# A change to a kernel

A Trainium2 kernel in raw Bass. Each change is traced through the code before it is run; then its result is given, and at the end why.

## The inputs

From the reference program:

~~~python
D_MODEL = 1024
BATCH = 1
SEQ = 512
DEPTH = 1
CHUNK = 64
EPS = 1e-6
ATT_HEADS = 16
ATT_KV_HEADS = 2
HEAD_DIM = 64
ATT_GROUP = ATT_HEADS // ATT_KV_HEADS
ATT_WIDTH = ATT_HEADS * HEAD_DIM
KV_WIDTH = ATT_KV_HEADS * HEAD_DIM
WINDOW = 128
WINDOW_CHUNKS = WINDOW // CHUNK
KEY_BLOCK = (WINDOW_CHUNKS + 1) * CHUNK
ROPE_DIM = HEAD_DIM // 4
ROPE_THETA = 500000.0
SG_BLOCK = 128
SG_GROUPS = 8
SG_WIDTH = 1024
SG_GROUP_WIDTH = SG_WIDTH // SG_GROUPS
N_BRANCHES = 2
IN_SIZES = [ATT_WIDTH, KV_WIDTH, KV_WIDTH, ATT_WIDTH,
            SG_WIDTH, SG_WIDTH, SG_WIDTH,
            N_BRANCHES * D_MODEL]
IN_WIDTH = int(sum(IN_SIZES))
IN_SPLITS = [int(s) for s in np.cumsum(IN_SIZES)[:-1]]
N_META = 16
D_MIX = D_MODEL
D_POOL = D_MIX // 4
POOL_WINDOWS = (2, 4, 8, 16)
POOL_GROUPS = len(POOL_WINDOWS)
POOL_GW = D_POOL // POOL_GROUPS
D_CONV = D_MIX // 4
CONV_K = 31
D_RNN = D_MIX - D_POOL - D_CONV
RG_HEADS = 8
RG_HD = D_RNN // RG_HEADS
RG_CONV_K = 4
RG_C = 8.0
def setup_inputs(seed=0):
    out = dict(first_inputs(seed))
    for name, value in second_inputs(seed + 1).items():
        if name != "x":
            out[name + "_2"] = value
    return out
def setup_inputs(seed=0):
    import zlib
    import numpy as np
    out = dict(_drawn_inputs(seed))
    spreads = {}
    factors = {'b_merge': 23.925,
     'att_sinks': 48.332,
     'sg_ln_g': 8.0,
     'sg_ln_b': 40.453,
     'convb_dw_b_2': 5.869,
     'convb_ln_g_2': 3.67,
     'convb_ln_b_2': 8.0,
     'rg_b_a_2': 62.499,
     'rg_b_x_2': 42.084,
     'sg_b': 3.02}
    for name, (base, spread) in spreads.items():
        noise = np.random.default_rng([zlib.crc32(name.encode()), seed]).standard_normal(out[name].shape)
        drawn = base * np.exp(spread * noise) if base else spread * noise
        out[name] = __import__('jax').numpy.asarray(drawn.astype(out[name].dtype))
    for name, factor in factors.items():
        out[name] = (out[name] * factor).astype(out[name].dtype)
    return out
~~~

## The kernel

This version passes the check below. Parts that the changes do not touch are left out, as marked.

~~~python
import concourse.bass as bass
from concourse import mybir
from contextlib import ExitStack
F32 = mybir.dt.float32
R32 = mybir.dt.float32r
ALU = mybir.AluOpType
ACT = mybir.ActivationFunctionType
AX = mybir.AxisListType
D = 1024
S = 512
NM = 16
SM = S + NM
EPS = 1e-6
KINDS = ("_high", "_low", "_inverse", "_turned", "_products")
class Book:
    def __init__(self, new_sem):
        self.new_sem, self.sems, self.count, self.value = new_sem, {}, {}, {}
    def restart(self):
        self.count = dict.fromkeys(self.count, 0)
    def kind(self, name):
        return next(("all" + k for k in KINDS if name.endswith(k)), name)
    def done(self, name, key=None, by=1):
        kind = self.kind(name)
        if kind not in self.sems:
            self.sems[kind] = self.new_sem("s_" + kind)
        self.count[kind] = self.count.get(kind, 0) + by
        self.value[name, key] = self.count[kind]
        return self.sems[kind], by
class Waits:
    def __init__(self, engine, book):
        self.engine, self.book, self.passed = engine, book, {}
    def wait_ge(self, name, key=None):
        kind = self.book.kind(name)
        value = self.book.value[name, key] if key is not None else self.book.count[kind]
        if self.passed.get(kind, 0) < value:
            self.passed[kind] = value
            self.engine.wait_ge(self.book.sems[kind], value)
class CountOnly:
    def nothing(self, *a, **k):
        return self
# ... lines 41 to 44 left out
    def wait_ge(self, name, key=None):
        pass
def weight_blocks():
    blocks, tiles = [], []
    def cols(nm, r0, c0, n, kk=8, per=2):
# ... lines 50 to 79 left out
        tiles.extend((None, (i, n, h)) for n in range(7) for h in range(2))
    return blocks, tiles
J_Q, J_ZA, J_U, J_V, J_GATE, J_GS, J_SGO, J_WO = 2, 10, 18, 34, 42, 58, 66, 74
J_IN2, J_CG, J_OUT2, J_UP = 82, 92, 96, 104
GATE2, VALUE2, CX2, POOL2 = (82, 86), (83, 87), (84, 85, 88, 89), (90, 91)
ROTATING = (1, 2, 0, 3)
UP_BANKS = (4, 5, 0, 1, 2, 3, 4, 5), (6, 7, 0, 1, 2, 3, 4, 5)
MLP_ORDER = (4, 5, 6, 7, 0, 1, 2, 3)
SWAPPED = [8 + i if i < 8 else i - 8 if i < 16 else i for i in range(32)]
TAPS = 22
P11, P_7, P_5, P12, P_6, P_3, P_4 = range(7)
LOW_BY_DVE = ((P_7, 1), (P12, 1), (P_3, 1))
def build(nc, t):
    with ExitStack() as ctx:
        def sb(name, shape, dt=F32):
            return ctx.enter_context(nc.sbuf_tensor(name, shape, dt))
        b = Book(lambda name: ctx.enter_context(nc.semaphore(name)))
        Fm = sb("Fm", [128, 4, 4224])
        Hl = sb("Hl", [128, 8, 512], R32)
        Ah = sb("Ah", [128, 4224], R32)
        Al = sb("Al", [128, 4224], R32)
        raw = sb("raw", [128, 2, 8, 256])
        whi = sb("whi", [128, 3, 8, 128], R32)
        wlo = sb("wlo", [128, 3, 8, 128], R32)
        P = sb("P", [128, 2048])
# ... lines 105 to 111 left out
        with ExitStack() as first:
            Hh = first.enter_context(nc.sbuf_tensor("Hh", [128, 8, 512], R32))
            M = first.enter_context(nc.sbuf_tensor("M", [128, 5120], R32))
            Vt = first.enter_context(nc.sbuf_tensor("Vt", [128, 4, 2, 128], R32))
        X = sb("X", [128, 8, 512])
        w12_w22 = sb("w12_w22", [128, 3072])
        x_part = sb("x_part", [128, 2048], R32)
        x_sum_7 = sb("x_sum_7", [128, 1024])
        ps = ctx.enter_context(nc.psum_tensor("ps", [128, 8, 512], F32))
        def f(ap):
            return ap.bitcast(F32)
        F1, F2, F3, F4 = (Fm[:, i, 0:4096].rearrange("p (k n) -> p k n", k=8) for i in range(4))
        F1f, F2f, F3f, F4f = (Fm[:, i, 0:4096] for i in range(4))
        A8h = Ah[:, 0:4096].rearrange("p (k n) -> p k n", k=8)
        A8l = Al[:, 0:4096].rearrange("p (k n) -> p k n", k=8)
        AMh = Ah[:, :].rearrange("p (k n) -> p k n", k=8)
# ... lines 128 to 142 left out
        RB = Rb[:, 0:512]
# ... lines 144 to 161 left out
        def q_at(part):
            return qs[part].rearrange("p (j n e c) -> p j n e c", j=4, n=8, e=2)
# ... lines 164 to 199 left out
        cg = A14[:, 4264:6312].rearrange("p (c n) -> p c n", c=4)
        sgt = A14[:, 6312:7368].rearrange("p (c n) -> p c n", c=2)
        cv = A14[:, 7368:8392].rearrange("p (c n) -> p c n", c=2)
        B4 = Fm[:, 3, :]
        xc = B4[:, 0:2112].rearrange("p (c n) -> p c n", c=4)
        w_set = [[B4[:, 2112 + 528 * i:2640 + 528 * i] for i in range(3)],
                 [B4[:, 3696:4224], P[:, 0:528], P[:, 528:1056]]]
# ... lines 207 to 211 left out
        def at_cg(c):
            return ps[:, c, :] if c < 3 else cg[:, c]
        tmpf = tmp[:].rearrange("p i n -> p (i n)")
        ones_r, sums_h, sums_l = Ah[:, 4096:4224], x_part[:, 0:512], x_part[:, 512:1024]
        OT, Z = (F.rearrange("p (t c) -> p t c", t=4) for F in (F1f, F3f))
        Hl_flat = Hl[:].rearrange("p k n -> p (k n)")
        by4 = lambda ap: ap.rearrange("p (k n) -> p k n", k=4)
        by2 = lambda ap: ap.rearrange("p (k n) -> p k n", k=2)
# ... lines 220 to 226 left out
        acc = [by2(F4f[:, 1024 * i:1024 * i + 1024]) for i in range(4)]
        acc_of = {P11: 0, P_7: 1, P_5: 2, P_6: 3}
# ... lines 229 to 231 left out
        blocks, tiles = weight_blocks()
        n_tiles = len(tiles)
        def raw_block(blk):
            _, _, _, kk, per = blocks[blk]
            return raw[:, blk % 2].rearrange("p k n -> p (k n)")[:, 0:1024 * per].rearrange("p (k n) -> p k n", k=kk)
        def quarter(q, r, h):
            return by2(quarters[q, r][:, 1024 * h:1024 * h + 1024])
        def raw_tile(j):
            blk, i = tiles[j]
            if blk is None:
                _, n, h = i
                if n == P_7:
                    return w_sum3[h]
                return quarter(*{P11: (0, 0), P12: (1, 0), P_3: (1, 1)}.get(n, (0, 1)), h)
            n = 1024 // blocks[blk][3]
            return raw_block(blk)[:, :, n * i:n * i + n]
        def tile_rows(j):
            return 2 if tiles[j][0] is None else blocks[tiles[j][0]][3]
        def w_tile(w, j):
            return w[:, j % 3].rearrange("p k n -> p (k n)").rearrange("p (k n) -> p k n", k=tile_rows(j))
        def w_hi(j):
            return w_tile(whi, j)
        def w_lo(j):
            return w_tile(wlo, j)
        def low_ready(j):
            return ("w_low" if tiles[j][0] is None and tiles[j][1][1:] in LOW_BY_DVE else "lo"), j
        def last_tile(blk):
            return max(j for j in range(n_tiles) if tiles[j][0] == blk)
        def pair_banks(j):
            return (0, 1) if (j - J_IN2) % 2 == 0 else (2, 3)
        def up_tile(part, n):
            return J_UP + 22 * part + n
        def down_tile(part, n, h):
            return J_UP + 22 * part + 8 + 2 * n + h
        def down_bank(n, r):
            return 2 * (n % 4) + r
        def x_half(rows, features):
            return X[:, 4 * features:4 * features + 4, 256 * rows:256 * rows + 256]
        def x_operand(n):
            return {P11: x_half(0, 0), P_7: x_sum7, P12: x_half(0, 1), P_4: x_half(1, 1)}.get(n, x_sum)
        def x_slot(part, n):
            return x_parts[(7 * part + n) % 3]
        def y_half(rows, cols):
            return OT[:, 2 * rows:2 * rows + 2, 512 * cols:512 * cols + 512]
        def slot(u):
            return tmp[:, u % 7, 0:512]
        U_Q, U_ZA, U_PV, U_GATE, U_GS, U_SGO, U_META = 2, 10, 18, 34, 42, 50, 58
# ... lines 279 to 294 left out
                    w.wait_ge("lo", last_tile(blk - 2))
# ... lines 296 to 404 left out
        def tensor_program(e, w):
            def product(j, groups, xh, xl, x_ready, ks=range(8), free=(), start=True, stop=True, tail=0, between={}):
                w.wait_ge("hi", j)
                kk = blocks[tiles[j][0]][3]
                ks = list(ks)
                order = []
                for part in (ks[:len(ks) - tail], ks[len(ks) - tail:]):
                    order += [(k, w_hi, x) for k in part for x in (xh, xl)] + [(k, w_lo, xh) for k in part]
                for g, banks in enumerate(groups):
                    for ev in free[g:g + 1]:
                        w.wait_ge(*ev)
                    for n, (k, of, x) in enumerate(order):
                        if (g, n) in between:
                            between[g, n]()
                        w.wait_ge(*x_ready(k))
                        if of is w_lo:
                            w.wait_ge("lo", j)
                        for bk, c0, c1 in banks:
                            mm = e.matmul(ps[:, bk, 0:c1 - c0], of(j)[:, k % kk, 128 * g:128 * g + 128], x[:, k, c0:c1],
                                          start=(start and n == 0), stop=(stop and n == len(order) - 1))
                    mm.then_inc(*b.done("products", (j, g)))
# ... lines 426 to 735 left out
            def mlp_sums():
                w.wait_ge("mlp_ones", 0)
                w.wait_ge("mlp_sums_low", 0)
                for n, x in enumerate((sums_h, sums_l)):
                    mm = e.matmul(ps[:, 6, :], ones_r, x, start=(n == 0), stop=(n == 1))
                mm.then_inc(*b.done("mlp_row_sums", 0))
            def residual(n):
                bk = 7 - n % 2
                if n > 1:
                    w.wait_ge("residual_set", n - 2)
                elif n == 1:
                    w.wait_ge("mlp_mean", 0)
                w.wait_ge("x1_late", n)
                for i in range(4):
                    mm = e.transpose(ps[:, bk, 128 * i:128 * i + 128], F3[:, n, 128 * i:128 * i + 128], ident[:])
                mm.then_inc(*b.done("residual_turned", n))
            def down(part, n):
                xh, xl = x_slot(part, n)
                w.wait_ge("a_high", (part, n))
                for h in range(2):
                    j = down_tile(part, n, h)
                    w.wait_ge("hi", j)
                    ks = (2 * h, 2 * h + 1)
                    for low in range(2):
                        for r in range(2):
                            if h == 0 and low == 0:
                                w.wait_ge(*down_free(part, n, r))
                            for k, x in ([(k, xh) for k in ks] if low else [(k, x) for x in (xh, xl) for k in ks]):
                                if x is xl:
                                    w.wait_ge("a_low", (part, n))
                                if low:
                                    w.wait_ge(*low_ready(j))
                                of = w_lo if low else w_hi
                                mm = e.matmul(ps[:, down_bank(n, r), :], x[:, k, 128 * r:128 * r + 128], of(j)[:, k % 2],
                                              start=(h == 0 and low == 0 and k == 0 and x is xh), stop=(h == 1 and low == 1 and k == 3))
                            if low and (h or r):
                                mm.then_inc(*b.done("products", (j, r)))
            def down_free(part, n, r):
                if n >= 4:
                    return "down_out", (part, n - 4, r)
                if part == 0 and n == 3:
                    return "residual_set", 7
                return "drained", up_tile(part, (2, 4, 6, 0)[n] + r)
            for part in range(4):
                for n in range(8):
                    j = up_tile(part, n)
                    bk = UP_BANKS[min(part, 1)][n]
                    if part:
                        free = [("down_out", (part - 1, 3 + n // 2, n % 2))]
                    else:
                        free = [("drained", j - 6)] if n >= 6 else [("x1_late", bk)] if bk < 4 else [("conv_low", bk - 4)]
                    product(j, [[(bk, 0, 512)]], A8h, A8l, lambda k: ("u3_low", k), MLP_ORDER, free=free)
                    if part == 0 and n == 2:
                        mlp_sums()
                    if part == 0 and 3 <= n < 7:
# ... lines 791 to 794 left out
            xh, xl = x_slot(3, P_4)
            w.wait_ge("a_low", (3, P_4))
            order = [(k, w_hi, x) for k in range(4) for x in (xh, xl)] + [(k, w_lo, xh) for k in range(4)]
            for r, c0, c1, bk in ((0, 0, 512, 4), (1, 0, 256, 5), (1, 256, 512, 6)):
                if bk == 6:
                    w.wait_ge("down_out", (3, 3, 0))
                else:
                    w.wait_ge(*down_free(3, P_4, r))
                for m, (k, of, x) in enumerate(order):
                    j = down_tile(3, P_4, k // 2)
                    w.wait_ge("hi", j)
                    if of is w_lo:
                        w.wait_ge(*low_ready(j))
                    mm = e.matmul(ps[:, bk, 0:c1 - c0], x[:, k, 128 * r:128 * r + 128], of(j)[:, k % 2, c0:c1],
                                  start=(m == 0), stop=(m == 11))
                mm.then_inc(*b.done("last_products", (2 + r, c0 // 256)))
        def scalar_program(e, w):
            def copy(out, src, scale=1.0):
                return e.activation(out, src, ACT.Copy, scale=scale)
            def cast(j):
                blk, i = tiles[j]
                if blk is not None:
                    w.wait_ge(f"raw_in{blk % 2}", blk)
                else:
                    part, n, h = i
                    if n in (P11, P12, P_3):
                        w.wait_ge(f"quarter{int(n != P11)}{int(n == P_3)}_in", part)
                    else:
                        w.wait_ge({P_7: "w_sum7", P_5: "w_sum5", P_6: "w_sum6", P_4: "w_sum4"}[n], (part, h))
                if j >= 3:
                    w.wait_ge("products", (j - 3, 1 if tiles[j - 3][0] is None else {8: 0, 4: 1, 2: 3}[tile_rows(j - 3)]))
                copy(w_hi(j), raw_tile(j)).then_inc(*b.done("hi", j))
            def x_high(k):
                w.wait_ge("gn_set", 0)
                w.wait_ge("x_turned", k)
                copy(Hh[:, k], ps[:, 4 + k % 4, :], g_n[:, k:k + 1]).then_inc(*b.done("x_high", k))
            def first_high(i):
                w.wait_ge("first_in1", 0)
                copy(whi[:, i, 4:8], raw_block(0)[:, 4:8, 128 * i:128 * i + 128]).then_inc(*b.done("hi", i))
            def identity(key):
                copy(id_r, ident[:]).then_inc(*b.done("id_set", key))
# ... lines 836 to 1223 left out
            def residual(n):
                w.wait_ge("x1_late", 3)
                w.wait_ge("residual_turned", n)
                src = ps[:, 7 - n % 2, :].rearrange("p (t c) -> p t c", t=4)
                copy(OT[:, :, 128 * n:128 * n + 128], src).then_inc(*b.done("residual_set", n))
            def a_high(part, n):
                if n in (P11, P12, P_4):
                    w.wait_ge("act_set", (part, 3 if n == P11 else 7))
                else:
                    w.wait_ge("x_sum", (part, n))
                if (part, n) > (0, 2):
                    before = 7 * part + n - 3
                    w.wait_ge("products", (down_tile(before // 7, before % 7, 1), 1))
                else:
                    w.wait_ge("products", (J_UP - 1, 3))
                copy(x_slot(part, n)[0], x_operand(n)).then_inc(*b.done("a_high", (part, n)))
            cast(106)
            w.wait_ge("products", (J_UP - 1, 3))
            copy(ones_r, ones[:]).then_inc(*b.done("mlp_ones", 0))
            for n in range(4):
# ... lines 1244 to 1249 left out
            cast(108)
            w.wait_ge("mlp_inverse", 0)
            e.activation(RB, RB, ACT.Sqrt).then_inc(*b.done("mlp_factor", 0))
            for n in range(3, 7):
                cast(up_tile(0, n) + 2)
                residual(2 * n - 6)
                residual(2 * n - 5)
                if n > 4:
                    a_high(0, n - 5)
            cast(up_tile(0, 7) + 2)
            for part in range(4):
                if part:
                    for n in range(8):
                        cast(up_tile(part, n) + 2)
                        if n in (5, 6):
                            a_high(part, n - 5)
                for i in range(14):
                    if part < 3 or i < 12:
                        cast(down_tile(part, 0, i) + 2)
                    for n in {1: (P_5,), 2: (P12,), 4: (P_6,), 8: (P_3,), 9: (P_4,)}.get(i, ()):
                        a_high(part, n)
            def square(r, c0, n, o, total):
                return e.activation(F2f[:, o:o + n], OT[:, r, c0:c0 + n], ACT.Square, accum_out=total)
# ... lines 1273 to 1283 left out
            for r in range(4):
                w.wait_ge(*(("down_out", (3, P12, r)) if r < 2 else ("y22_set", 0)))
                square(r, 512 * (r // 2), 512, 512 * r, ssq[:, 2 * r:2 * r + 1]).then_inc(*b.done("first_square", r))
            for r in range(2):
# ... lines 1288 to 1297 left out
        def vector_program(e, w):
            def step():
                return b.done("vector_step")
            def low(out, src, high):
                return e.tensor_tensor(out, src, f(high), ALU.subtract)
            def scaled(out, bk, R, j):
                e.tensor_tensor(out, ps[:, bk, :], R, ALU.mult).then_inc(*b.done("drained", j))
# ... lines 1305 to 1642 left out
                e.tensor_tensor(F3[:, n], ps[:, ROTATING[n % 4], :], F4[:, n], ALU.add).then_inc(*b.done("drained", j))
# ... lines 1644 to 1687 left out
                e.tensor_tensor(half(out), ps[:, b0:b1 + 1, 0:264], half(Rb[:]), ALU.mult).then_inc(*b.done("drained", j))
# ... lines 1689 to 1762 left out
                e.tensor_tensor(at_cg(c), ps[:, c, :], Rb[:, 16:SM], ALU.mult).then_inc(*b.done("drained", j))
# ... lines 1764 to 1888 left out
                e.tensor_tensor(F3[:, m], ps[:, m % 4, :], F3[:, m], ALU.add).then_inc(*b.done("x1_late", m))
            def u3_low(m):
                w.wait_ge("u3_high", m)
                e.scalar_tensor_tensor(A8l[:, m], F3[:, m], g_u[:, m:m + 1], f(A8h[:, m]), ALU.mult,
                                       ALU.subtract).then_inc(*b.done("u3_low", m))
            for m in (4, 0):
                x1_late(m)
# ... lines 1896 to 1909 left out
            w.wait_ge("mlp_row_sums", 0)
            e.tensor_scalar(RB, ps[:, 6, :], 1.0 / D, EPS, ALU.mult, ALU.add).then_inc(*b.done("mlp_mean", 0))
            w.wait_ge("mlp_mean", 0)
            e.reciprocal(RB, RB).then_inc(*b.done("mlp_inverse", 0))
            def act(part, n):
                j, y = up_tile(part, n), X[:, n]
                if n == 0:
                    w.wait_ge(*(("a_low", (part - 1, P_4)) if part else ("products", (J_UP - 1, 3))))
                w.wait_ge("products", (j, 0))
                w.wait_ge("mlp_factor", 0)
                scaled(y, UP_BANKS[min(part, 1)][n], RB, j)
                w.wait_ge("drained", j)
                e.scalar_tensor_tensor(y, y, 0.0, y, ALU.max, ALU.mult).then_inc(*b.done("act_set", (part, n)))
            def x_sums(part, n):
                one, other, old = {P_7: (x_half(1, 0), x_half(0, 0), None), P_5: (x_half(1, 0), x_half(1, 1), None),
                                   P_6: (x_half(0, 0), x_sum, P_5), P_3: (x_half(0, 1), x_sum, P_6)}[n]
                w.wait_ge("act_set", (part, 3 if n == P_7 else 7))
                if old is not None:
                    w.wait_ge("a_low", (part, old))
                elif part:
                    w.wait_ge("a_low", (part - 1, P_3))
                e.tensor_tensor(x_operand(n), one, other, ALU.subtract).then_inc(*b.done("x_sum", (part, n)))
            def a_low(part, n):
                w.wait_ge("a_high", (part, n))
                low(x_slot(part, n)[1], x_operand(n), x_slot(part, n)[0]).then_inc(*b.done("a_low", (part, n)))
            def w_sum(part, n, h):
                out = w_sum3[h] if n == P_7 else quarter(0, 1, h)
                if n == P_7:
                    w.wait_ge("quarter01_in", part)
                    w.wait_ge("quarter11_in", part)
                    if part:
                        w.wait_ge(*low_ready(down_tile(part - 1, P_7, h)))
                elif n == P_5:
                    w.wait_ge("w_sum7", (part, h))
                    w.wait_ge("quarter00_in", part)
                else:
                    w.wait_ge("quarter10_in", part)
                    w.wait_ge(*low_ready(down_tile(part, P_5 if n == P_6 else P_6, h)))
                other = {P_7: (1, 1), P_5: (0, 0), P_6: (1, 1), P_4: (1, 0)}[n]
                name = {P_7: "w_sum7", P_5: "w_sum5", P_6: "w_sum6", P_4: "w_sum4"}[n]
                e.tensor_tensor(out, quarter(0, 1, h), quarter(*other, h), ALU.add).then_inc(*b.done(name, (part, h)))
            def w_low(part, n, h):
                j = down_tile(part, n, h)
                w.wait_ge("hi", j)
                low(w_lo(j), raw_tile(j), w_hi(j)).then_inc(*b.done("w_low", j))
            def add(y, x, op=ALU.add):
                e.tensor_tensor(y, y, x, op).then_inc(*step())
                w.wait_ge("vector_step")
            def out(part, n):
                for r in range(2):
                    bank = ps[:, down_bank(n, r), :]
                    y = (acc[acc_of[n]][:, r] if n in acc_of else
                         y_half(0, 0)[:, r] if n == P12 else y_half(0, 1)[:, r] if n == P_3 else y_half(1, 0)[:, r])
                    w.wait_ge("products", (down_tile(part, n, 1), r))
                    signal = b.done("down_out", (part, n, r))
                    if n in acc_of and part == 0:
                        e.tensor_copy(y, bank).then_inc(*signal)
                    else:
                        if n not in acc_of and part == 0:
                            w.wait_ge("residual_set", 7)
                        elif part:
                            w.wait_ge("down_out", (part - 1, n, r))
                        e.tensor_tensor(y, bank, y, ALU.add).then_inc(*signal)
            def last_out(n):
                for r in range(2):
                    bank = ps[:, down_bank(n, r), :]
                    w.wait_ge("products", (down_tile(3, n, 1), r))
                    signal = b.done("down_out", (3, n, r))
                    if n == P_6:
                        w.wait_ge("down_out", (3, P11, r))
                        e.tensor_tensor(acc[3][:, r], bank, acc[0][:, r], ALU.subtract).then_inc(*signal)
                        continue
                    if n in (P11, P12):
                        y, y2 = y_half(0, 0)[:, r], None
                    else:
                        y, y2 = y_half(1, 1)[:, r], y_half(1, 0)[:, r] if n == P_7 else y_half(0, 1)[:, r]
                    w.wait_ge("vector_step")
                    e.tensor_tensor(y, y, bank, ALU.add).then_inc(*(signal if n == P12 else step()))
                    if n == P11:
                        e.tensor_copy(acc[0][:, r], bank).then_inc(*signal)
                    elif n != P12:
                        e.tensor_tensor(y2, y2, bank, ALU.subtract if n == P_7 else ALU.add).then_inc(*signal)
            def spread_sums():
                add(acc[3], acc[0], ALU.subtract)
                add(y_half(0, 0), acc[0])
                add(acc[2], acc[3])
                add(y_half(0, 1), acc[2])
                add(y_half(1, 1), acc[2])
                add(y_half(1, 1), acc[1])
                add(y_half(1, 0), acc[1], ALU.subtract)
                add(y_half(1, 0), acc[3], ALU.subtract)
            for part in range(4):
                last = part == 3
                if part:
                    out(part - 1, P_4)
                for n in range(4):
                    act(part, n)
                x_sums(part, P_7)
                act(part, 4)
                a_low(part, P11)
                w_sum(part, P_7, 0)
                act(part, 5)
                a_low(part, P_7)
                w_sum(part, P_7, 1)
                act(part, 6)
                if last:
                    spread_sums()
                w_sum(part, P_5, 0)
                w_sum(part, P_5, 1)
                act(part, 7)
                x_sums(part, P_5)
                a_low(part, P_5)
                w_low(part, P_7, 1)
                last_out(P11) if last else out(part, P11)
                a_low(part, P12)
                x_sums(part, P_6)
                last_out(P_7) if last else out(part, P_7)
                w_sum(part, P_6, 0)
                w_sum(part, P_6, 1)
                a_low(part, P_6)
                w_low(part, P12, 1)
                last_out(P_5) if last else out(part, P_5)
                x_sums(part, P_3)
                last_out(P12) if last else out(part, P12)
                a_low(part, P_3)
                w_sum(part, P_4, 0)
                w_low(part, P_3, 1)
                if not last:
                    out(part, P_6)
                    w_sum(part, P_4, 1)
                    a_low(part, P_4)
                    out(part, P_3)
            w_sum(3, P_4, 1)
            last_out(P_6)
            a_low(3, P_4)
            def times_g(r, c0, n, name, key):
                e.tensor_tensor(Z[:, r, c0:c0 + n], OT[:, r, c0:c0 + n], gl[:, c0:c0 + n], ALU.mult).then_inc(
                    *b.done(name, key))
            def first_mean(r):
                w.wait_ge("first_square", r)
                e.tensor_scalar(v4[:, r:r + 1], ssq[:, 2 * r:2 * r + 1], 1.0 / D, EPS, ALU.mult, ALU.add).then_inc(
                    *b.done("first_mean", r))
            def last_add(r, i, bk, c0, n):
                y = OT[:, r, c0:c0 + n]
                w.wait_ge(*(("products", (down_tile(3, P_3, 1), r)) if r < 2 else ("last_products", (r, i))))
                e.tensor_tensor(y, ps[:, bk, 0:n], y, ALU.add).then_inc(*b.done("last_added", (r, i)))
                w.wait_ge("last_added", (r, i))
                times_g(r, c0, n, "last_times", r if (r, i) != (3, 0) else (r, i))
            def last_mean(r, i):
                so_far, mean = v4[:, r:r + 1], v4[:, 4 + r:5 + r]
                last = r < 3 or i == 1
                total = R3[:, 0:1] if i else ssq[:, 2 * r + 1:2 * r + 2]
                w.wait_ge("last_square", (r, i))
                w.wait_ge(*(("vector_step",) if i else ("first_mean", r)))
                e.scalar_tensor_tensor(mean if last else so_far, total, 1.0 / D, so_far, ALU.mult, ALU.add).then_inc(
                    *step())
                if last:
                    w.wait_ge("vector_step")
                    e.reciprocal(mean, mean).then_inc(*b.done("final_inverse", r))
            def scale_left(r):
                cut = 512 if r < 3 else 640
                w.wait_ge("final_factor", r)
                w.wait_ge("first_times", r)
                w.wait_ge("last_times", r)
                e.tensor_scalar(Z[:, r, 0:cut], Z[:, r, 0:cut], R4[:, r:r + 1], None, ALU.mult).then_inc(
                    *b.done("scaled_left", r))
            w.wait_ge("down_out", (3, P_6, 1))
            add(y_half(0, 1), acc[3])
            w.wait_ge("final_g_in", 0)
            for r in range(2):
                times_g(r, 0, 512, "first_times", r)
            e.tensor_tensor(y_half(1, 1), y_half(1, 1), acc[3], ALU.add).then_inc(*b.done("y22_set", 0))
            add(y_half(1, 0), acc[3], ALU.subtract)
            w.wait_ge("y22_set", 0)
            for r in range(2, 4):
                times_g(r, 512, 512, "first_times", r)
            for r in range(2):
                last_add(r, 0, down_bank(P_3, r), 512, 512)
            for r in range(4):
                first_mean(r)
            for r in range(2):
                last_mean(r, 0)
            for r in range(2):
                scale_left(r)
            last_add(2, 0, 4, 0, 512)
            last_mean(2, 0)
            scale_left(2)
            last_add(3, 0, 5, 0, 256)
            last_mean(3, 0)
            last_add(3, 1, 6, 256, 256)
            last_mean(3, 1)
            scale_left(3)
        def gpsimd_program(e, w):
            def first_low(i, h):
                w.wait_ge(*(("hi", i) if h else ("first_hi_v", i)))
                for part in range(2 * h, 2 * h + 2):
                    k = slice(2 * part, 2 * part + 2)
                    ins = e.tensor_tensor(wlo[:, i, k], raw_block(0)[:, k, 128 * i:128 * i + 128], f(whi[:, i, k]),
                                          ALU.subtract)
                    ins.then_inc(*b.done("lo", ("first", i, part)))
                if h:
                    b.value["lo", i] = b.count["lo"]
            def low(j):
                kk = tile_rows(j)
                n = 1024 // kk
                if low_ready(j)[0] != "lo":
                    return
                w.wait_ge("hi", j)
                for part in range(4):
                    cut = ((slice(part * kk // 4, (part + 1) * kk // 4), slice(None)) if kk >= 4
                           else (slice(None), slice(part * n // 4, (part + 1) * n // 4)))
                    ins = e.tensor_tensor(w_lo(j)[:, *cut], raw_tile(j)[:, *cut], f(w_hi(j))[:, *cut], ALU.subtract)
                ins.then_inc(*b.done("lo", j))
# ... lines 2123 to 2208 left out
_INS = ["x", "norm_g", "w_in", "b_merge", "att_sinks", "sg_w", "sg_b", "sg_ln_g", "sg_ln_b", "w_att_out", "w_sg_out",
# ... lines 2210 to 2228 left out
def kernel(**inputs):
# ... lines 2230 to 2237 left out
    for name, a in named.items():
        a = _np.ascontiguousarray(a)
        arrays[f"in_{name}"] = a
        t[name] = nc.dram_tensor(f"in_{name}", a.shape, _mybir.dt.from_np(a.dtype), kind="ExternalInput").ap()
    t["out"] = nc.dram_tensor("out_0", (1, S, D), _mybir.dt.float32, kind="ExternalOutput").ap()
# ... lines 2243 to 2246 left out
~~~

## The check

Each version is built for the chip and then run in the instruction-level simulator with its race detector on. The run must end, and the outputs must be finite and agree with the reference within bounds. A version can fail by a data race, a semaphore race, a deadlock, NaN or inf, wrong values, a read of memory that it has not written, or a refusal by the build. The simulator fills memory that was never written with NaN and refuses most reads of bytes that still belong to an earlier tile. The race detector takes semaphore waits and drains, with what follows from them, as order. Queue order serves between TensorE's matmuls and transposes, except in the row-tile case below; on another engine it does not order a compute instruction's write after an earlier compute instruction's read, whatever the distance. It also counts as data races, when nothing orders them, two engines on one PSUM bank and 32-partition quadrant, reads included; two matmuls from different row tiles of one tiling mode into one bank and quadrant; and two Pool instructions in which different Q7 cores both read or both write the same 16 partitions, the cores being counted from each operand's start partition. A wait on an engine's compute instruction covers its earlier compute instructions. Most reads of SBUF or PSUM bytes last written under another tensor's name are refused, padding included.

## Change 1, to the kernel above

~~~diff
--- before.py
+++ after.py
@@ -83,18 +83,16 @@
 J_IN2, J_CG, J_OUT2, J_UP = 82, 92, 96, 104
 GATE2, VALUE2, CX2, POOL2 = (82, 86), (83, 87), (84, 85, 88, 89), (90, 91)
 ROTATING = (1, 2, 0, 3)
-UP_BANKS = (4, 5, 0, 1, 2, 3, 4, 5), (6, 7, 0, 1, 2, 3, 4, 5)
 MLP_ORDER = (4, 5, 6, 7, 0, 1, 2, 3)
 SWAPPED = [8 + i if i < 8 else i - 8 if i < 16 else i for i in range(32)]
 TAPS = 22
 P11, P_7, P_5, P12, P_6, P_3, P_4 = range(7)
-LOW_BY_DVE = ((P_7, 1), (P12, 1), (P_3, 1))
 def build(nc, t):
     with ExitStack() as ctx:
         def sb(name, shape, dt=F32):
             return ctx.enter_context(nc.sbuf_tensor(name, shape, dt))
         b = Book(lambda name: ctx.enter_context(nc.semaphore(name)))
-        Fm = sb("Fm", [128, 4, 4224])
+        Fm = sb("Fm", [128, 3, 4224])
         Hl = sb("Hl", [128, 8, 512], R32)
         Ah = sb("Ah", [128, 4224], R32)
         Al = sb("Al", [128, 4224], R32)
@@ -113,15 +111,17 @@
             Hh = first.enter_context(nc.sbuf_tensor("Hh", [128, 8, 512], R32))
             M = first.enter_context(nc.sbuf_tensor("M", [128, 5120], R32))
             Vt = first.enter_context(nc.sbuf_tensor("Vt", [128, 4, 2, 128], R32))
+            F3f = first.enter_context(nc.sbuf_tensor("F3", [128, 4096], F32))[:]
         X = sb("X", [128, 8, 512])
         w12_w22 = sb("w12_w22", [128, 3072])
         x_part = sb("x_part", [128, 2048], R32)
         x_sum_7 = sb("x_sum_7", [128, 1024])
+        w_more = sb("w_more", [128, 2, 2, 1024], R32)
         ps = ctx.enter_context(nc.psum_tensor("ps", [128, 8, 512], F32))
         def f(ap):
             return ap.bitcast(F32)
-        F1, F2, F3, F4 = (Fm[:, i, 0:4096].rearrange("p (k n) -> p k n", k=8) for i in range(4))
-        F1f, F2f, F3f, F4f = (Fm[:, i, 0:4096] for i in range(4))
+        F1f, F2f, F4f = (Fm[:, i, 0:4096] for i in range(3))
+        F1, F2, F3, F4 = (F.rearrange("p (k n) -> p k n", k=8) for F in (F1f, F2f, F3f, F4f))
         A8h = Ah[:, 0:4096].rearrange("p (k n) -> p k n", k=8)
         A8l = Al[:, 0:4096].rearrange("p (k n) -> p k n", k=8)
         AMh = Ah[:, :].rearrange("p (k n) -> p k n", k=8)
@@ -200,7 +200,7 @@
         cg = A14[:, 4264:6312].rearrange("p (c n) -> p c n", c=4)
         sgt = A14[:, 6312:7368].rearrange("p (c n) -> p c n", c=2)
         cv = A14[:, 7368:8392].rearrange("p (c n) -> p c n", c=2)
-        B4 = Fm[:, 3, :]
+        B4 = Fm[:, 2, :]
         xc = B4[:, 0:2112].rearrange("p (c n) -> p c n", c=4)
         w_set = [[B4[:, 2112 + 528 * i:2640 + 528 * i] for i in range(3)],
                  [B4[:, 3696:4224], P[:, 0:528], P[:, 528:1056]]]
@@ -213,7 +213,7 @@
             return ps[:, c, :] if c < 3 else cg[:, c]
         tmpf = tmp[:].rearrange("p i n -> p (i n)")
         ones_r, sums_h, sums_l = Ah[:, 4096:4224], x_part[:, 0:512], x_part[:, 512:1024]
-        OT, Z = (F.rearrange("p (t c) -> p t c", t=4) for F in (F1f, F3f))
+        OT, Z = (F.rearrange("p (t c) -> p t c", t=4) for F in (F1f, X[:].rearrange("p k n -> p (k n)")))
         Hl_flat = Hl[:].rearrange("p k n -> p (k n)")
         by4 = lambda ap: ap.rearrange("p (k n) -> p k n", k=4)
         by2 = lambda ap: ap.rearrange("p (k n) -> p k n", k=2)
@@ -247,14 +247,18 @@
             return raw_block(blk)[:, :, n * i:n * i + n]
         def tile_rows(j):
             return 2 if tiles[j][0] is None else blocks[tiles[j][0]][3]
-        def w_tile(w, j):
-            return w[:, j % 3].rearrange("p k n -> p (k n)").rearrange("p (k n) -> p k n", k=tile_rows(j))
+        def w_place(part, j):
+            m = j - J_UP - 8
+            w = (whi, wlo)[part][:, (j if m < 0 else J_UP + 8 + m % 5) % 3].rearrange("p k n -> p (k n)")
+            if m >= 0 and m % 5 > 2:
+                w = w_more[:, m % 5 - 3, part]
+            return w.rearrange("p (k n) -> p k n", k=tile_rows(j))
         def w_hi(j):
-            return w_tile(whi, j)
+            return w_place(0, j)
         def w_lo(j):
-            return w_tile(wlo, j)
+            return w_place(1, j)
         def low_ready(j):
-            return ("w_low" if tiles[j][0] is None and tiles[j][1][1:] in LOW_BY_DVE else "lo"), j
+            return ("w_low" if tiles[j][0] is None else "lo"), j
         def last_tile(blk):
             return max(j for j in range(n_tiles) if tiles[j][0] == blk)
         def pair_banks(j):
@@ -263,8 +267,14 @@
             return J_UP + 22 * part + n
         def down_tile(part, n, h):
             return J_UP + 22 * part + 8 + 2 * n + h
-        def down_bank(n, r):
-            return 2 * (n % 4) + r
+        def up_bank(part, n):
+            if part == 0 and n < 2:
+                return 4 + n
+            return 2 * ((9 * part + n // 2) % 2) + n % 2
+        def down_bank(part, n, r):
+            if n in (P_3, P_4):
+                return (4 if n == P_3 else 6) + r
+            return 2 * ((9 * part + 4 + n) % 2) + r
         def x_half(rows, features):
             return X[:, 4 * features:4 * features + 4, 256 * rows:256 * rows + 256]
         def x_operand(n):
@@ -751,6 +761,7 @@
                 mm.then_inc(*b.done("residual_turned", n))
             def down(part, n):
                 xh, xl = x_slot(part, n)
+                kept = n in (P_3, P_4)
                 w.wait_ge("a_high", (part, n))
                 for h in range(2):
                     j = down_tile(part, n, h)
@@ -758,33 +769,39 @@
                     ks = (2 * h, 2 * h + 1)
                     for low in range(2):
                         for r in range(2):
-                            if h == 0 and low == 0:
+                            if h == 0 and low == 0 and not (kept and part):
                                 w.wait_ge(*down_free(part, n, r))
                             for k, x in ([(k, xh) for k in ks] if low else [(k, x) for x in (xh, xl) for k in ks]):
                                 if x is xl:
                                     w.wait_ge("a_low", (part, n))
                                 if low:
-                                    w.wait_ge(*low_ready(j))
+                                    w.wait_ge("w_low", j)
                                 of = w_lo if low else w_hi
-                                mm = e.matmul(ps[:, down_bank(n, r), :], x[:, k, 128 * r:128 * r + 128], of(j)[:, k % 2],
-                                              start=(h == 0 and low == 0 and k == 0 and x is xh), stop=(h == 1 and low == 1 and k == 3))
+                                first = h == 0 and low == 0 and k == 0 and x is xh
+                                last = h == 1 and low == 1 and k == 3
+                                mm = e.matmul(ps[:, down_bank(part, n, r), :], x[:, k, 128 * r:128 * r + 128],
+                                              of(j)[:, k % 2], start=(first and not (kept and part)),
+                                              stop=(last and not (kept and part < 3)))
                             if low and (h or r):
                                 mm.then_inc(*b.done("products", (j, r)))
             def down_free(part, n, r):
-                if n >= 4:
-                    return "down_out", (part, n - 4, r)
-                if part == 0 and n == 3:
-                    return "residual_set", 7
-                return "drained", up_tile(part, (2, 4, 6, 0)[n] + r)
+                if n == P_4:
+                    return "residual_set", 7 - r
+                if n == P_3:
+                    return "drained", up_tile(0, r)
+                if n in (P11, P_7):
+                    return "drained", up_tile(part, (4 if n == P11 else 6) + r)
+                return "down_out", (part, {P_5: P11, P12: P_7, P_6: P_5}[n], r)
             for part in range(4):
                 for n in range(8):
-                    j = up_tile(part, n)
-                    bk = UP_BANKS[min(part, 1)][n]
-                    if part:
-                        free = [("down_out", (part - 1, 3 + n // 2, n % 2))]
+                    if part == 0:
+                        free = (("conv_low", n) if n < 2 else ("x1_late", n) if n < 4 else ("x1_late", n - 4) if n < 6
+                                else ("drained", up_tile(0, n - 4)))
                     else:
-                        free = [("drained", j - 6)] if n >= 6 else [("x1_late", bk)] if bk < 4 else [("conv_low", bk - 4)]
-                    product(j, [[(bk, 0, 512)]], A8h, A8l, lambda k: ("u3_low", k), MLP_ORDER, free=free)
+                        free = (("down_out", (part - 1, P12 if n < 2 else P_6, n % 2)) if n < 4 else
+                                ("drained", up_tile(part, n - 4)))
+                    product(up_tile(part, n), [[(up_bank(part, n), 0, 512)]], A8h, A8l, lambda k: ("u3_low", k), MLP_ORDER,
+                            free=[free])
                     if part == 0 and n == 2:
                         mlp_sums()
                     if part == 0 and 3 <= n < 7:
@@ -795,18 +812,16 @@
             xh, xl = x_slot(3, P_4)
             w.wait_ge("a_low", (3, P_4))
             order = [(k, w_hi, x) for k in range(4) for x in (xh, xl)] + [(k, w_lo, xh) for k in range(4)]
-            for r, c0, c1, bk in ((0, 0, 512, 4), (1, 0, 256, 5), (1, 256, 512, 6)):
-                if bk == 6:
-                    w.wait_ge("down_out", (3, 3, 0))
-                else:
-                    w.wait_ge(*down_free(3, P_4, r))
+            for r, c0, c1, bk in ((0, 0, 512, 6), (1, 0, 256, 7), (1, 256, 512, down_bank(3, P12, 0))):
+                if bk < 4:
+                    w.wait_ge("down_out", (3, P12, 0))
                 for m, (k, of, x) in enumerate(order):
                     j = down_tile(3, P_4, k // 2)
                     w.wait_ge("hi", j)
                     if of is w_lo:
-                        w.wait_ge(*low_ready(j))
+                        w.wait_ge("w_low", j)
                     mm = e.matmul(ps[:, bk, 0:c1 - c0], x[:, k, 128 * r:128 * r + 128], of(j)[:, k % 2, c0:c1],
-                                  start=(m == 0), stop=(m == 11))
+                                  start=(m == 0 and bk < 4), stop=(m == 11))
                 mm.then_inc(*b.done("last_products", (2 + r, c0 // 256)))
         def scalar_program(e, w):
             def copy(out, src, scale=1.0):
@@ -821,8 +836,13 @@
                         w.wait_ge(f"quarter{int(n != P11)}{int(n == P_3)}_in", part)
                     else:
                         w.wait_ge({P_7: "w_sum7", P_5: "w_sum5", P_6: "w_sum6", P_4: "w_sum4"}[n], (part, h))
-                if j >= 3:
-                    w.wait_ge("products", (j - 3, 1 if tiles[j - 3][0] is None else {8: 0, 4: 1, 2: 3}[tile_rows(j - 3)]))
+                m = j - J_UP - 8
+                before = j - 5 if m >= 5 else j - 3
+                if m in (3, 4):
+                    w.wait_ge("residual_turned", 7)
+                elif before >= 0:
+                    group = 1 if tiles[before][0] is None else {8: 0, 4: 1, 2: 3}[tile_rows(before)]
+                    w.wait_ge("products", (before, group))
                 copy(w_hi(j), raw_tile(j)).then_inc(*b.done("hi", j))
             def x_high(k):
                 w.wait_ge("gn_set", 0)
@@ -1250,23 +1270,35 @@
             cast(108)
             w.wait_ge("mlp_inverse", 0)
             e.activation(RB, RB, ACT.Sqrt).then_inc(*b.done("mlp_factor", 0))
-            for n in range(3, 7):
+            def act_square(part, n):
+                w.wait_ge("drained", up_tile(part, n))
+                e.activation(X[:, n], X[:, n], ACT.Square).then_inc(*b.done("act_set", (part, n)))
+            for n in range(3, 8):
                 cast(up_tile(0, n) + 2)
-                residual(2 * n - 6)
-                residual(2 * n - 5)
-                if n > 4:
+                if n < 7:
+                    residual(2 * n - 6)
+                    residual(2 * n - 5)
+                for i in {3: (0,), 4: (1, 2), 5: (3,), 6: (4,), 7: (5, 6)}[n]:
+                    act_square(0, i)
+                if n in (5, 6):
                     a_high(0, n - 5)
-            cast(up_tile(0, 7) + 2)
             for part in range(4):
                 if part:
                     for n in range(8):
-                        cast(up_tile(part, n) + 2)
-                        if n in (5, 6):
-                            a_high(part, n - 5)
+                        cast(up_tile(part, n) + 4)
+                        if n:
+                            act_square(part, n - 1)
+                        if n in (4, 5):
+                            a_high(part, n - 4)
+                act_square(part, 7)
+                if part == 0:
+                    cast(down_tile(0, 0, 0) + 2)
+                    cast(down_tile(0, 0, 0) + 3)
                 for i in range(14):
-                    if part < 3 or i < 12:
-                        cast(down_tile(part, 0, i) + 2)
-                    for n in {1: (P_5,), 2: (P12,), 4: (P_6,), 8: (P_3,), 9: (P_4,)}.get(i, ()):
+                    j = down_tile(part, 0, 0) + i + 4
+                    if j < n_tiles:
+                        cast(j)
+                    for n in {1: (P_5,), 2: (P12,), 4: (P_6,), 7: (P_3,), 8: (P_4,)}.get(i, ()):
                         a_high(part, n)
             def square(r, c0, n, o, total):
                 return e.activation(F2f[:, o:o + n], OT[:, r, c0:c0 + n], ACT.Square, accum_out=total)
@@ -1912,14 +1944,13 @@
             w.wait_ge("mlp_mean", 0)
             e.reciprocal(RB, RB).then_inc(*b.done("mlp_inverse", 0))
             def act(part, n):
-                j, y = up_tile(part, n), X[:, n]
+                j = up_tile(part, n)
                 if n == 0:
                     w.wait_ge(*(("a_low", (part - 1, P_4)) if part else ("products", (J_UP - 1, 3))))
                 w.wait_ge("products", (j, 0))
                 w.wait_ge("mlp_factor", 0)
-                scaled(y, UP_BANKS[min(part, 1)][n], RB, j)
-                w.wait_ge("drained", j)
-                e.scalar_tensor_tensor(y, y, 0.0, y, ALU.max, ALU.mult).then_inc(*b.done("act_set", (part, n)))
+                e.scalar_tensor_tensor(X[:, n], ps[:, up_bank(part, n), :], 0.0, RB, ALU.max, ALU.mult).then_inc(
+                    *b.done("drained", j))
             def x_sums(part, n):
                 one, other, old = {P_7: (x_half(1, 0), x_half(0, 0), None), P_5: (x_half(1, 0), x_half(1, 1), None),
                                    P_6: (x_half(0, 0), x_sum, P_5), P_3: (x_half(0, 1), x_sum, P_6)}[n]
@@ -1948,8 +1979,8 @@
                 other = {P_7: (1, 1), P_5: (0, 0), P_6: (1, 1), P_4: (1, 0)}[n]
                 name = {P_7: "w_sum7", P_5: "w_sum5", P_6: "w_sum6", P_4: "w_sum4"}[n]
                 e.tensor_tensor(out, quarter(0, 1, h), quarter(*other, h), ALU.add).then_inc(*b.done(name, (part, h)))
-            def w_low(part, n, h):
-                j = down_tile(part, n, h)
+            def w_low(part, i):
+                j = down_tile(part, 0, 0) + i
                 w.wait_ge("hi", j)
                 low(w_lo(j), raw_tile(j), w_hi(j)).then_inc(*b.done("w_low", j))
             def add(y, x, op=ALU.add):
@@ -1957,22 +1988,18 @@
                 w.wait_ge("vector_step")
             def out(part, n):
                 for r in range(2):
-                    bank = ps[:, down_bank(n, r), :]
-                    y = (acc[acc_of[n]][:, r] if n in acc_of else
-                         y_half(0, 0)[:, r] if n == P12 else y_half(0, 1)[:, r] if n == P_3 else y_half(1, 0)[:, r])
+                    bank = ps[:, down_bank(part, n, r), :]
+                    y = y_half(0, 0)[:, r] if n == P12 else acc[acc_of[n]][:, r]
                     w.wait_ge("products", (down_tile(part, n, 1), r))
                     signal = b.done("down_out", (part, n, r))
-                    if n in acc_of and part == 0:
+                    if n != P12 and part == 0:
                         e.tensor_copy(y, bank).then_inc(*signal)
                     else:
-                        if n not in acc_of and part == 0:
-                            w.wait_ge("residual_set", 7)
-                        elif part:
-                            w.wait_ge("down_out", (part - 1, n, r))
+                        w.wait_ge(*(("down_out", (part - 1, n, r)) if part else ("residual_set", 7)))
                         e.tensor_tensor(y, bank, y, ALU.add).then_inc(*signal)
             def last_out(n):
                 for r in range(2):
-                    bank = ps[:, down_bank(n, r), :]
+                    bank = ps[:, down_bank(3, n, r), :]
                     w.wait_ge("products", (down_tile(3, n, 1), r))
                     signal = b.done("down_out", (3, n, r))
                     if n == P_6:
@@ -1999,49 +2026,53 @@
                 add(y_half(1, 0), acc[1], ALU.subtract)
                 add(y_half(1, 0), acc[3], ALU.subtract)
             for part in range(4):
-                last = part == 3
-                if part:
-                    out(part - 1, P_4)
+                send = last_out if part == 3 else lambda n, part=part: out(part, n)
                 for n in range(4):
                     act(part, n)
                 x_sums(part, P_7)
                 act(part, 4)
                 a_low(part, P11)
                 w_sum(part, P_7, 0)
+                w_sum(part, P_7, 1)
                 act(part, 5)
                 a_low(part, P_7)
-                w_sum(part, P_7, 1)
-                act(part, 6)
-                if last:
-                    spread_sums()
                 w_sum(part, P_5, 0)
                 w_sum(part, P_5, 1)
+                act(part, 6)
+                if part == 3:
+                    spread_sums()
+                w_low(part, 0)
+                w_low(part, 1)
                 act(part, 7)
+                w_low(part, 2)
                 x_sums(part, P_5)
+                w_low(part, 3)
                 a_low(part, P_5)
-                w_low(part, P_7, 1)
-                last_out(P11) if last else out(part, P11)
+                w_low(part, 4)
+                send(P11)
+                w_low(part, 5)
                 a_low(part, P12)
+                w_sum(part, P_6, 0)
                 x_sums(part, P_6)
-                last_out(P_7) if last else out(part, P_7)
-                w_sum(part, P_6, 0)
+                send(P_7)
+                w_low(part, 6)
                 w_sum(part, P_6, 1)
+                w_low(part, 7)
                 a_low(part, P_6)
-                w_low(part, P12, 1)
-                last_out(P_5) if last else out(part, P_5)
+                send(P_5)
+                w_low(part, 8)
                 x_sums(part, P_3)
-                last_out(P12) if last else out(part, P12)
+                w_low(part, 9)
+                w_sum(part, P_4, 0)
+                send(P12)
+                w_low(part, 10)
                 a_low(part, P_3)
-                w_sum(part, P_4, 0)
-                w_low(part, P_3, 1)
-                if not last:
-                    out(part, P_6)
-                    w_sum(part, P_4, 1)
-                    a_low(part, P_4)
-                    out(part, P_3)
-            w_sum(3, P_4, 1)
-            last_out(P_6)
-            a_low(3, P_4)
+                w_sum(part, P_4, 1)
+                w_low(part, 11)
+                send(P_6)
+                w_low(part, 12)
+                a_low(part, P_4)
+                w_low(part, 13)
             def times_g(r, c0, n, name, key):
                 e.tensor_tensor(Z[:, r, c0:c0 + n], OT[:, r, c0:c0 + n], gl[:, c0:c0 + n], ALU.mult).then_inc(
                     *b.done(name, key))
@@ -2084,19 +2115,20 @@
             for r in range(2, 4):
                 times_g(r, 512, 512, "first_times", r)
             for r in range(2):
-                last_add(r, 0, down_bank(P_3, r), 512, 512)
+                last_add(r, 0, down_bank(3, P_3, r), 512, 512)
             for r in range(4):
                 first_mean(r)
             for r in range(2):
                 last_mean(r, 0)
             for r in range(2):
                 scale_left(r)
-            last_add(2, 0, 4, 0, 512)
+            last_add(2, 0, 6, 0, 512)
             last_mean(2, 0)
             scale_left(2)
-            last_add(3, 0, 5, 0, 256)
+            last_add(3, 0, 7, 0, 256)
+            add(OT[:, 3, 256:512], ps[:, 7, 256:512])
             last_mean(3, 0)
-            last_add(3, 1, 6, 256, 256)
+            last_add(3, 1, down_bank(3, P12, 0), 256, 256)
             last_mean(3, 1)
             scale_left(3)
         def gpsimd_program(e, w):
~~~

### Trace

**1. The hunks, in order.**
- `UP_BANKS` and `LOW_BY_DVE` go. `Fm` falls from 4 planes to 3, and `F3` becomes a tensor inside `first`.
- `w_more` [128,2,2,1024] R32 is added after `x_sum_7`. F4 and `B4` move to `Fm[:, 2]`, and `Z` now views `X`.
- `w_place` gives five weight places from tile 112 on. Every down tile's low part is signalled as `w_low`.
- `up_bank` and `down_bank(part, n, r)` are new. P_3 and P_4 stay in banks 4-7 over all four parts.
- `cast` waits on j-5, or on `residual_turned`. `act_square` moves the squaring to ScalarE. DVE issues `w_low(part, i)` for all 14 tiles.
- `out` no longer handles P_3 and P_4. The tail reads banks 6, 7, 0 and has one extra `add`.

**2. Space and aliasing.** `first` holds Hh 16384 + M 20480 + Vt 4096 + F3 16384 = 57344 bytes. The tensors after it hold X 16384 + w12_w22 12288 + x_part 8192 + x_sum_7 4096 + w_more 16384 = 57344 bytes. The later group fits exactly. `Fm` loses 16896 bytes, so the total falls by 512. By position `w_more` lies on F3, and X stays on Hh.

**3. Is F3 dead when `w_more` is first written?** Tiles m=3 and 4 (115, 116) wait `w.wait_ge("residual_turned", 7)`. PE issues that transpose after part-0 up products that waited on every `u3_low` and after `mlp_sums`, which waited on `mlp_sums_low`, so the DVE and ScalarE reads of F3 precede it. The low half is written by `w_low` after `hi`, which comes later still. Nothing printed reads F3 afterwards, since `Z` moved to X. This closes on the residual wait.

**4. Weight places.** m=0,1,2 give (112+m)%3 = 1,2,0, last held by 109,110,111, which is j-3. From m=5, `before = j - 5` has the same m%5. Example: 117 waits products (112,1); an h=0 down tile signals key 1 only, at r=1, and that exists. Tile 130 (m=18) waits (125,1). Tile 134 waits (129,0). The last tile, 191, waits on 186, which is P_6 h0 of part 3 and is signalled. The P_4 tiles of part 3, which give no `products`, are never awaited.

**5. Banks.** Part 0 ups use 4,5,2,3,0,1,2,3. Their frees are conv_low 0,1; x1_late 2,3; x1_late 0,1; drained up 2,3. Part 0 downs: P11 0,1; P_7 2,3; P_5 0,1; P12 2,3; P_6 0,1. P11 waits on drained up 4,5 and P_7 on up 6,7, the right banks. Part 1 ups use 2,3,0,1,2,3,0,1. The first pair waits on P12's `down_out` (2,3), the next on P_6's (0,1). Part 1 P11 is on 2,3, where up 4,5 were. Part 3: P12 is on 0,1 and P_6 on 2,3.

**6. Kept banks.** P_3 in part 0 waits on drained up 0,1 (banks 4,5). P_4 waits on `residual_set` 7-r: residual 7 used bank 6 and residual 6 used bank 7. After that, no printed matmul, up or down, of another group touches 4-7. `start` is set only at the first matmul of part 0. The Trainium skill's PSUM page says a matmul without `first_mm` adds where the written bit is set, so the sums carry through the parts.

**7. The last P_4.** Bank 6 takes r=0 fully. Bank 7 takes columns 0:256 of r=1. Bank 0 takes columns 256:512 with a start, after `("down_out", (3, P12, 0))`, whose bank is 0. Bank 7's columns 256:512 hold parts 0-2, and `add(OT[:, 3, 256:512], ps[:, 7, 256:512])` brings them in. Bank 0 is added by `last_add(3, 1, ...)`. Does PE still write bank 7 during that add? No: `last_products` (3,0) was awaited by `last_add(3, 0, 7, ...)`, and only bank 0 follows. The `add` waits on its own step before the next in-place write.

**8. Are the removed outputs replaced?** P_3 and P_4 formerly reached `y_half(0,1)` and `y_half(1,0)` in each part. `last_add` now adds banks 4,5 to rows 0,1 columns 512: and banks 6,7,0 to rows 2,3 columns 0:512. The residual remains in OT. DVE's wait on `residual_set` 7 survives in `out(0, P12)`, before `spread_sums`.

**9. Activation.** max(ps,0)·RB, squared, equals the old product because RB is positive. There is one PSUM input plus SBUF RB, which is legal. `act_square` waits on `drained`; in-place Square overlaps exactly. When part p+1 overwrites X, `act` n=0 waits on `a_low(part-1, P_4)`, which followed `a_high` of P_4 and every earlier DVE reader.

**10. Z on X.** `times_g` writes X after `a_low(3, P_4)` read it. Queue order does not cover that write. However, `add(y_half(0, 1), acc[3])` issues after `a_low` and waits on `vector_step`, covering earlier DVE reads; ScalarE's reads precede through `a_high`. PE never reads X. Closed.

**11. Deadlock, part 0.** Scalar n=5 casts 111 (up4) and does act_square 3, releasing `x_sums(P_7)`. At n=7 act_square 5,6 need DVE acts 5,6; DVE needs a_high P11 and P_7, already issued at n=5,6. `w_low(0,2)` needs hi 114, which follows act_square 7; act 7 precedes that `w_low`. Cast 117 needs products 112, whose lows come before. a_high P12 follows cast 118, which needs 113; `w_low` 1 came earlier. a_low P_6 needs cast 120, hence w_sum6(0) and products 115; both stand earlier on DVE. Cast 124 needs w_sum4(0) and 119; `w_low` 7 is earlier. Nothing circles.

**12. Deadlock, parts 1 and 3.** In part 1, cast 130 needs products 125, fed by `w_low` 13 of part 0. Cast 136 needs w_sum7, which DVE reaches after act 4 and a_low P11; a_high P11 came at n=4. act_square 6 needs a_low P_7, released at n=5. Part 3 casts stop at i=9, after a_high P_3 (i=7) and P_4 (i=8). No cycle appears.

**13. Same-engine reads of sums.** `spread_sums` reads acc[3] written by `out(2, P_6)`; part 3's act 0 waited on `a_low(2, P_4)`, a later DVE instruction. `last_out(P_6)` waits on (3, P11, r). w_sum6 overwrites quarter (0,1) after `w_low` of P_5, and w_sum4 after that of P_6.

**14. Unseen.** `load_quarter`, `load_block` and views such as A14 and gl are left out; their waits cannot be checked. `low_ready` still returns a key that exists for every down tile.

**15. Forecast.** No printed line yields a fault. The riskiest new access is the write of `w_more` over F3, closed by the wait on `residual_turned` 7; next is `Z` over X, closed by the `vector_step` wait. The remaining risk lies in the unseen loads and views. The expected outcome is that the version passes.

Verdict before the run: it passes the check (chance of passing: 80 in 100).

### Result

The version passed the check.

## Why change 1 passed

A near version deadlocked:

~~~text
DeadlockException: Deadlock detected!
simulate(): machine quiescent with 20 timeline(s) still parked — deadlock:
  core 0 I-1278: parked on SemWait { wait: SyncWait { sync_type: semaphore, id: 178, ant_name: Some("s_drained"), wait_mode: sem_ge_imm, wait_value: Some(94), wait_reg: None }, receive_overhead_ns: 8 }
  core 0 I-235: parked on SemWait { wait: SyncWait { sync_type: semaphore, id: 227, ant_name: Some("s_w_sum5"), wait_mode: sem_ge_imm, wait_value: Some(2), wait_reg: None }, receive_overhead_ns: 0 }
[cut]
~~~

From that version to this one:

~~~diff
--- before.py
+++ after.py
@@ -1279,5 +1279,5 @@
                     residual(2 * n - 6)
                     residual(2 * n - 5)
-                for i in {3: (0, 1), 4: (2, 3), 5: (4, 5), 6: (6,)}.get(n, ()):
+                for i in {3: (0,), 4: (1, 2), 5: (3,), 6: (4,), 7: (5, 6)}[n]:
                     act_square(0, i)
                 if n in (5, 6):
@@ -1289,6 +1289,6 @@
                         if n:
                             act_square(part, n - 1)
-                        if n in (5, 6):
-                            a_high(part, n - 5)
+                        if n in (4, 5):
+                            a_high(part, n - 4)
                 act_square(part, 7)
                 if part == 0:
~~~

The place most easily broken is the order of `act_square` against `a_high` on ScalarE in part 0, because DVE needs both in turn. DVE runs `act(part, 4)`, then `a_low(part, P11)`, and only then `act(part, 5)`. `a_low` waits on `w.wait_ge("a_high", (part, n))`, and `act_square(0, 5)` waits on the `drained` signal that `act(0, 5)` raises.

The line `{3: (0,), 4: (1, 2), 5: (3,), 6: (4,), 7: (5, 6)}[n]` puts squares 5 and 6 at n = 7, after `a_high(0, n - 5)` has been issued for P11 (n = 5) and P_7 (n = 6).

The near version had `5: (4, 5)`, so square 5 stood ahead of P11's `a_high`: ScalarE waited for act 5, act 5 stood behind `a_low` P11, and that waited for the `a_high` behind square 5. The message's `s_drained` wait for 94 is likely this one, by ScalarE; no engine is named. PE's P11 wait on the same signal is not reached, since `down` first waits on the `a_high` of P11. The `s_w_sum5` wait for 2 fits the same stall, since DVE issues `w_sum(part, P_5, 1)` after act 5; its waiter is likely in left-out code.

The rule is the code's: one instruction stream per engine, each wait holding what follows. The later-part move of `a_high` closes no cycle that the printed order shows.

On a chip. No chip run of this version is shown, and a pass in the simulator leaves that open.

The trace in hindsight. The forecast was right. Step 11 decided it: squares 5 and 6 follow the `a_high` of P11 and P_7, exactly the order that the near version lacked. One label there is false if it names the tile: "casts 111 (up4)". `cast(up_tile(0, n) + 2)` at n = 5 gives 104 + 5 + 2 = 111, which is `up_tile(0, 7)`; up 4 is 108, whose products that cast waits on. The cycle argument does not use it. Its "both stand earlier on DVE" is loose too: products 115 come from PE, and what stands earlier on DVE is the `w_low(0, 3)` that they need. Recounted and right: 57344 bytes for both groups in step 2, the 512-byte fall, the places and waits of step 4, the banks of step 5, and the stop at i = 9 in step 12. Step 14 left the loads and views open as left-out code; the run settles that they hold in the simulator under its race detector.

To carry over. When work moves to another engine's queue, walk both queues together: each moved instruction that waits on a producer must stand after every signal that the producer's engine needs before reaching it, here `a_high` before the square of the next `act`.
